# A change to a kernel

A Trainium2 kernel in raw Bass. Each change is traced through the code before it is run; then its result is given, and at the end why.

## The inputs

From the reference program:

~~~python
D_MODEL = 1024
BATCH = 1
SEQ = 256
DEPTH = 2
D_NSA = 512
D_LRU = 512
D_CONV = 512
D_MIX = D_NSA + D_LRU + D_CONV
HEAD_DIM = 64
N_HEADS = D_NSA // HEAD_DIM
N_KV = 2
N_REP = N_HEADS // N_KV
KV_W = N_KV * HEAD_DIM
L_CMP = 32
S_CMP = 16
CMP_HIDDEN = 256
L_SLC = 64
K_SEL = 16
WINDOW = 512
Q_BLOCK = 128
N_BRANCH = 3
ROPE_THETA = 10000.0
LRU_BLOCKS = 8
LRU_BLOCK_W = D_LRU // LRU_BLOCKS
LRU_CONV = 4
LRU_C = 8.0
CONV_K = 31
EPS = 1e-6
NEG = -1e30
FORCE = 1e4
COL_SIZES = (D_NSA, KV_W, KV_W, KV_W, KV_W, KV_W, KV_W, N_HEADS * N_BRANCH,
             D_NSA, D_LRU, D_LRU, D_CONV, D_CONV, D_CONV)
N_IN = D_NSA * 2 + KV_W * 6 + N_HEADS * N_BRANCH + D_LRU * 2 + D_CONV * 3
DEPTH_2 = 1
GRID_W = 64
CTX_LEN = 256
N_MOD = 6
MLA_HEADS = 4
MLA_Q_RANK = 256
MLA_KV_RANK = 128
MLA_NOPE = 128
MLA_ROPE = 64
MLA_V = 128
MLA_QK = MLA_NOPE + MLA_ROPE
ROPE_AXIS = MLA_ROPE // 2
ROPE_BASE = 10000.0
ML_HEADS = 4
ML_QK = 64
ML_V = 128
ML_CHUNK = 64
CONV_W = 3
PEER_HEADS = 8
def setup_inputs(seed=0):
    out = dict(first_inputs(seed))
    for name, value in second_inputs(seed + 1).items():
        if name != "x":
            out[name + "_2"] = value
    return out
def setup_inputs(seed=0):
    import zlib
    import numpy as np
    out = dict(_drawn_inputs(seed))
    spreads = {}
    factors = {'norm_g': 3.872,
     'b_gate': 8.0,
     'cmp_pos': 8.0,
     'lru_b_a': 8.0,
     'lru_b_i': 8.0,
     'conv_dw_b': 3.957,
     'conv_ln_g': 6.725,
     'conv_ln_b': 7.409,
     'final_g': 2.676,
     'b_ada_2': 5.685,
     'g_norm1_2': 8.0,
     'g_cq_2': 8.0,
     'g_ckv_2': 8.0,
     'g_qn_2': 8.0,
     'g_kn_2': 8.0,
     'b_igate_2': 64.0,
     'g_mlstm_2': 64.0,
     'g_norm2_2': 29.051}
    for name, (base, spread) in spreads.items():
        noise = np.random.default_rng([zlib.crc32(name.encode()), seed]).standard_normal(out[name].shape)
        drawn = base * np.exp(spread * noise) if base else spread * noise
        out[name] = __import__('jax').numpy.asarray(drawn.astype(out[name].dtype))
    for name, factor in factors.items():
        out[name] = (out[name] * factor).astype(out[name].dtype)
    return out
~~~

## The kernel

This version passes the check below. Parts that the changes do not touch are left out, as marked.

~~~python
from contextlib import ExitStack
import numpy as np
import concourse.bass as bass
from concourse import mybir
F32 = mybir.dt.float32
I32 = mybir.dt.int32
U32 = mybir.dt.uint32
ALU = mybir.AluOpType
ACT = mybir.ActivationFunctionType
AX = mybir.AxisListType
MUL, ADD, SUB, MAX, MIN = ALU.mult, ALU.add, ALU.subtract, ALU.max, ALU.min
P = 128
# ... lines 13 to 39 left out
SIDE = 32
# ... lines 41 to 73 left out
SIGNALS = {
# ... lines 75 to 81 left out
    "latent_by_dve": ("sT_ready", "ranks_normed", "head_inverse", "heads_normed", "att_max", "att_ready"),
# ... lines 83 to 90 left out
    "summed_by_pe": ("values_done", "att_values", "mix_done"),
# ... lines 92 to 121 left out
    def wait_ge(self, sem, value):
        if self.met.get(sem.name, 0) < value:
            self.engine.wait_ge(sem, value)
            self.met[sem.name] = value
# ... lines 126 to 141 left out
    def tt(self, out, a, b, op, tell=None, settled=True):
# ... lines 143 to 175 left out
    def f(self, out, a, func, tell=None, settled=True, **kw):
        if settled:
            self.settle()
        return self.mark(self.engine.activation(out, a, func, **kw), tell)
# ... lines 180 to 183 left out
    def tt(self, out, a, b, op, tell=None):
# ... lines 185 to 192 left out
class Banks:
# ... lines 194 to 197 left out
    def rotate(self, *rotation):
        self.rotation, self.newest = rotation, -1
# ... lines 200 to 218 left out
class Core:
    def __init__(self, nc, counted):
# ... lines 221 to 228 left out
        tiles = [nc.alloc_psum_tensor(f"bank{i}", [P, 512], F32)[:] for i in range(8)]
        self.banks = Banks(ev, self.pe, tiles)
# ... lines 231 to 233 left out
    def taken(self, *key):
        return self.at(*self.banks.emptied(*key))
# ... lines 236 to 392 left out
def first_tensor(c, m, block, K, l):
# ... lines 394 to 404 left out
    def by_token(name, tt, n=WIDE, l=l):
# ... lines 406 to 498 left out
    def scores(u, qt, i):
        nk = (qt + 1) * P
        banks = [take("scores", l, u + g) for g in range(KV)]
        for b in range(2):
            for g in range(KV):
                pe.mm(banks[g][:, b * T:b * T + nk], qT[g * HD:g * HD + HD, i, qt * P:qt * P + P],
                      kT[g * HD:g * HD + HD, b, 0:nk], tell=filled("scores", l, u + g) if b else None)
    def compressed_scores(u, qt):
        pe.wait_ge(*c.taken("kcT", l))
        banks = [take("c_scores", l, u, g) for g in range(KV)]
# ... lines 509 to 626 left out
    for step in range(STEPS):
        if step < len(UNITS):
# ... lines 629 to 631 left out
            elif g == 0:
                scores(step, qt, i)
# ... lines 634 to 780 left out
    for tt in range(NT):
# ... lines 782 to 809 left out
def first_vector(c, m, block, K, x, l):
# ... lines 811 to 817 left out
        step = {}
# ... lines 819 to 835 left out
    def rotate(tt, out, src, g, i, bank_tell=None, tell=None):
        n = g * i * 32
        shape = [P, g, i, 32]
        c4 = wide(cos[:, tt, :].unsqueeze(1).unsqueeze(1), shape)
        s4 = wide(sin[:, tt, :].unsqueeze(1).unsqueeze(1), shape)
        v1 = r1[:, 0:n].rearrange("p (g i d) -> p g i d", g=g, i=i)
        v2 = r2[:, 0:n].rearrange("p (g i d) -> p g i d", g=g, i=i)
        a, b = src[:, :, :, 0:32], src[:, :, :, 32:64]
        dve.tt(v1, a, c4, MUL)
        dve.tt(v2, b, s4, MUL)
        dve.tt(out[:, :, :, 0:32], v1, v2, SUB)
        dve.tt(v1, b, c4, MUL)
        dve.tt(v2, a, s4, MUL, tell=bank_tell)
        dve.tt(out[:, :, :, 32:64], v1, v2, ADD, tell=tell)
    def one_head(ap):
        return ap.rearrange("p (g i d) -> p g i d", g=KV, d=HD)
    def queries(tt, l=l):
        dve.wait_ge(*full("q", l, tt))
        rotate(tt, qr[:, tt, :].rearrange("p (i g d) -> p g i d", g=KV, d=HD), one_head(tile("q", l, tt)[:, :]), KV, REP,
               emptied("q", l, tt), ("q_rotated", l, tt))
    def compressed_rotated(tt, l=l):
# ... lines 857 to 861 left out
        rotate(tt, kr[:, 0:2, tt, :].rearrange("p b (g d) -> p b g d", d=HD), both[:, :, 0], 2, KV)
        dve.copy(vr[:, 0:2, tt, :].rearrange("p b (g d) -> p b g d", d=HD), both[:, :, 1], tell=emptied("kvc", l, tt))
    if l == 0:
# ... lines 865 to 871 left out
        queries(0)
# ... lines 873 to 902 left out
    queries(1)
# ... lines 904 to 907 left out
    for tt in range(NT):
        dve.wait_ge(*full("kvw", l, tt))
        bank = tile("kvw", l, tt)
        rotate(tt, one_head(kr[:, 2, tt, :]), one_head(bank[:, 0:P]), KV, 1, tell=("kw_rotated", l, tt))
# ... lines 912 to 933 left out
    def scores(u, qt, i, g):
        nk, b0 = (qt + 1) * P, 2 * (u % IN_FLIGHT)
        mask = K["mask2"][:, (NT - 1 - qt) * P:NT * P]
        if HEAD_BEFORE[u] is not None:
            dve.wait_ge(*full("turned", l, HEAD_BEFORE[u]))
        dve.wait_ge(*full("scores", l, u))
        for b in range(2):
            dve.with_total(S[:, b0 + b, 0:nk], tile("scores", l, u)[:, b * T:b * T + nk], mask, -(HD ** -0.5), 3e38,
                           ADD, MIN, mx[:, b0 + b:b0 + b + 1], tell=emptied("scores", l, u) if b else None)
# ... lines 943 to 951 left out
        dve.tt(pc, pc, wide(mc.unsqueeze(2), [P, HEADS, CMP_PAD]), SUB, tell=("c_shifted", l, u))
# ... lines 953 to 1019 left out
        dve.tt(conv, conv, wide(mean.unsqueeze(1), [P, FT, T]), SUB, tell=("conv_centred", l))
# ... lines 1021 to 1081 left out
        elif step in TAPS_AT and step != 3:
# ... lines 1083 to 1090 left out
    for step in range(STEPS):
        if step < len(UNITS):
# ... lines 1093 to 1095 left out
            elif g == 0:
                for e in range(KV):
                    scores(step + e, qt, i, e)
# ... lines 1099 to 1119 left out
    if l + 1 < DEPTH:
        queries(0, l + 1)
# ... lines 1122 to 1124 left out
def first_scalar(c, m, block, x, l):
# ... lines 1126 to 1173 left out
    def scores(u, qt, i, g):
        nk, b0 = (qt + 1) * P, 2 * (u % IN_FLIGHT)
        act.wait_ge(*c.taken("scores", l, u))
        for b in range(2):
            act.f(S[:, b0 + b, 0:nk], S[:, b0 + b, 0:nk], ACT.Exp, bias=mx[:, b0 + b:b0 + b + 1], scale=-1.0,
                  accum_out=sums[:, qt, 1 + b, g * REP + i:g * REP + i + 1],
                  tell=("weights_of_head", l, u) if b else None)
# ... lines 1181 to 1241 left out
    for step in range(STEPS):
        if step < len(UNITS):
            kind, qt, i, g = UNITS[step]
            if kind == "head":
                scores(step, qt, i, g)
# ... lines 1247 to 1270 left out
HEAD_WORK = ([("uq", 0, 0)] + [("ukv", i, i - NT if i >= NT else None) for i in range(TILES)] + [("uq", 1, 1)])
# ... lines 1272 to 1280 left out
def second_memory(nc, stack):
# ... lines 1282 to 1284 left out
    for name, shape, dt in (
            ("h2q", [P, 2, D], F32), ("hT", [P, 2 * KT * T], F32), ("gt2", [P, D], F32), ("w_pq", [P, KT, 2 * P], F32),
            ("keys", [P, 2, P], F32), ("keysT", [P, 2, P], F32), ("qT", [P, 2, P], F32), ("cand", [P, TOPK * TOPK], F32),
            ("rest", [P, TOPK * TOPK], F32), ("hot", [P, TOPK, TOPK], F32), ("diag", [P, BUFS, SIDE], F32),
            ("dot", [P, BUFS], F32), ("act", [P, BUFS], F32), ("spare", [P, 1], F32),
# ... lines 1290 to 1294 left out
def mix_memory(nc, stack, second, cond):
# ... lines 1296 to 1298 left out
    first, later = {}, {}
# ... lines 1300 to 1310 left out
        later[name] = tile(name + "1", shape)
# ... lines 1312 to 1320 left out
    m["fin_g"], m["sq"] = second["h2q"][:, 0], second["h2q"][:, 1]
# ... lines 1322 to 1354 left out
def mix_tensor(c, m, K):
# ... lines 1356 to 1414 left out
    def queries(i):
        view, landed = mix_weight(m, "uq")
        for half in range(2):
            bank = take("uq", i, half)
            pe.wait_ge(*at(*landed))
            for k in range(2):
                pe.mm(bank[:, 0:2 * QK], m["cqT"][:, k, i * P:i * P + P], view[:, k, half * 2 * QK:half * 2 * QK + 2 * QK],
                      start=k == 0, stop=k == 1, tell=filled("uq", i, half) if k else None)
# ... lines 1423 to 1449 left out
    def product(n):
        kind, i, _ = HEAD_WORK[n]
        if kind == "uq":
            queries(i)
        else:
            keys_values(i)
    last = len(HEAD_WORK) - 1
    tile = TileOnTensor(c, m, K, 0)
    product(0)
    product(1)
    fill("v", 2)
    for n in range(last - 1):
        heads_turned(n)
        product(n + 2)
        for work in HEAD_FILL.get(n, ()):
            fill(*work)
        if n == 1:
            columns()
    tile.levels(0)
    tile.lstm_scores(0)
    heads_turned(last - 1)
    pe.wait_ge(*c.taken("nope", last - 1))
    pe.wait_ge(*c.taken("rope", last - 1))
    tile.att_scores(0, 1)
    for h in range(MLA_H):
        if h == 2:
            order = [c.banks.rotation[(c.banks.newest + 1 + i) % 7] for i in range(7)]
            latest = c.banks.where(("att_scores", 0, 3))
            c.banks.rotate(*(bank for bank in order if bank != latest), latest)
        if h + 1 < MLA_H:
            tile.levels(h + 1)
            tile.lstm_scores(h + 1)
        if h == 1:
            tile.att_scores(2, 3)
        for work in TILE_FILL.get(h, ()):
# ... lines 1485 to 1495 stand in the diff
    tile.mix_out(0, range(4))
    tile.lstm_turned(1)
    tile.mix_out(1, range(2))
    tile.mix_out(1, range(2, 4))
    c.banks.rotate(5)
    take("o", 1)
    output_gate(m, c, range(KT // 2))
    c.banks.rotate(2, 3)
def output_gate(m, c, ks):
    view, landed = mix_weight(m, "o")
    bank = c.banks.tile("o", 1)
    c.pe.wait_ge(*c.at(*landed))
    for k in ks:
        c.pe.mm(bank[:, :], m["hT"][:, k, P:2 * P], view[:, k, :], start=k == 0, stop=k == KT - 1,
                tell=c.banks.filled("o", 1) if k == KT - 1 else None)
class TileOnTensor:
    def __init__(self, c, m, K, tt):
        self.c, self.m, self.K, self.tt, self.s = c, m, K, tt, m["tile"][tt]
        self.values, self.out = c.banks.tiles[(4, 6)[tt]], c.banks.tiles[6:8]
    def att_scores(self, *heads):
        c, m, tt = self.c, self.m, self.tt
        banks = [c.banks.take("att_scores", tt, h) for h in heads]
        for bank, h in zip(banks, heads):
            c.pe.mm(bank[:, :], self.s["qnT"][:, h, :], m["knT"][:, h, :], start=True, stop=False)
        for bank, h in zip(banks, heads):
            side = slice((h % 2) * ROPE2, (h % 2) * ROPE2 + ROPE2)
            c.pe.mm(bank[:, :], m["qrT"][side, h // 2, tt * P:tt * P + P], m["krT"][side, h // 2, :], start=False, stop=True,
                    tell=c.banks.filled("att_scores", tt, h))
    def att_turned(self, h):
        c, tt, p_sb = self.c, self.tt, self.s["p_sb"]
        bank = c.banks.take("att_turned", tt, h)
        c.pe.wait_ge(*c.taken("att_scores", tt, h))
# ... lines 1528 to 1530 left out
    def att_values(self, h):
        c, tt, PT = self.c, self.tt, self.s["PT"]
        c.pe.wait_ge(*c.taken("att_turned", tt, h))
        if h == 0 and tt:
            c.banks.leave(6)
        for ch in range(TILES):
            c.pe.mm(self.values[:, h * P:h * P + P], PT[:, h % PT.shape[1], ch * P:ch * P + P], self.m["vm"][:, ch, h, :],
                    start=ch == 0, stop=ch == TILES - 1, tell=("att_values", tt, h) if ch == TILES - 1 else None)
    def attention_turned(self):
        c, tt = self.c, self.tt
# ... lines 1541 to 1546 left out
        c, tt = self.c, self.tt
# ... lines 1548 to 1553 left out
        c, m, tt = self.c, self.m, self.tt
# ... lines 1555 to 1560 left out
        c, tt, W = self.c, self.tt, self.s["W"]
# ... lines 1562 to 1570 left out
        c, tt = self.c, self.tt
# ... lines 1572 to 1577 left out
        c, m, tt = self.c, self.m, self.tt
# ... lines 1579 to 1592 left out
        c, tt = self.c, self.tt
# ... lines 1594 to 1622 left out
def mix_vector(c, m, K, x):
# ... lines 1624 to 1650 left out
    def taken(o):
        dve.wait_ge(*full("qk", o))
        dst = qk_lat[:, o, 1:T + 1] if o < 4 else k_ctx[:, o - 4, 1:T + 1]
        dve.copy(dst, tile("qk", o)[:, 0:T], tell=emptied("qk", o))
# ... lines 1655 to 1737 left out
    dve.tt(E, F, M, ADD, tell=("E_sum", 0))
# ... lines 1739 to 1755 left out
        turn = heads[:, :, NOPE:QK].rearrange("p h (a e d) -> p h a e d", a=2, e=2)
        a, b = turn[:, :, :, 0, :], turn[:, :, :, 1, :]
        shape = [P, MLA_H, 2, 16]
        cos, sin = (wide(K[name][:, rope_tile * 32:rope_tile * 32 + 32].rearrange("p (a d) -> p a d", a=2)
                         .unsqueeze(1), shape) for name in ("cos2", "sin2"))
        dve.tt(r1, a, sin, MUL)
        dve.tt(r2, b, sin, MUL)
        dve.tt(a, a, cos, MUL)
        dve.tt(a, a, r2, SUB)
        dve.tt(b, b, cos, MUL)
        dve.tt(b, b, r1, ADD, tell=("heads_normed", n))
    def head_taken(n):
        kind, i, _ = HEAD_WORK[n]
        dst = m["tile"][i]["qnT"] if kind == "uq" else m["knT"][:, :, i * P:i * P + P]
        dve.wait_ge(*full("nope", n))
        dve.copy(dst, tile("nope", n)[:, :].rearrange("p (h t) -> p h t", h=MLA_H), tell=emptied("nope", n))
    def columns():
        dve.wait_ge(*full("lstm_cols"))
        bank = tile("lstm_cols")[:, 0:(TILES + NT) * ROWS2].rearrange("p (i r) -> p i r", r=ROWS2)
        for d in range(2):
            cols = bank[:, :, d * SIDE:d * SIDE + ML_H]
            dve.copy(m["gcol"][:, d], cols[:, 0:TILES, :])
            dve.copy(m["ecol"][:, :, :, d], cols[:, TILES:, :], tell=emptied("lstm_cols") if d else None)
    t = TileOnVector(c, m, K, x, 0)
    last = len(HEAD_WORK) - 1
    head_mean(0)
    head_norm(0)
    head_rotated(0)
    for n in range(last - 1):
        head_mean(n + 1)
        head_norm(n + 1)
        head_rotated(n + 1)
# ... lines 1788 to 1796 stand in the diff
        if h + 1 < MLA_H:
            t.masked(h + 1)
            t.att_max(h + 1)
        for name, o in TILE_FILL.get(h, ()):
            if name == "gate":
                gate_rows(o)
        if h + 1 < MLA_H:
            t.scored(h + 1)
        if h == 0:
            head_norm(last)
        if h == 1:
            head_rotated(last)
        if h == 2:
            gate_rows(10)
            head_taken(last)
        if h == MLA_H - 1:
            t.lstm_summed(0)
    t.attention_out()
    t.lstm_gated(0)
    gate_rows(11)
    t.lstm_summed(1)
    t.lstm_gated(1)
    t.mixed()
    t.mean_inverse()
    t.normed()
class TileOnVector:
    def __init__(self, c, m, K, x, tt):
        self.c, self.m, self.K, self.x, self.tt, self.s = c, m, K, x, tt, m["tile"][tt]
        self.values, self.out = c.banks.tiles[(4, 6)[tt]], c.banks.tiles[6:8]
    def att_max(self, h):
        c, tt = self.c, self.tt
        at_h = self.m["small"][:, 40 + 2 * (h % 2):42 + 2 * (h % 2)]
        if h >= 2:
            c.dve.wait_ge(*c.taken("att_scores", tt, h - 2))
        c.dve.wait_ge(*c.full("att_scores", tt, h))
        c.dve.total(at_h[:, 0:1], c.banks.tile("att_scores", tt, h)[:, :], MAX)
        c.dve.ts(at_h[:, 1:2], at_h[:, 0:1], -QK ** -0.5, MUL, tell=("att_max", tt, h))
    def attention_out(self):
        c, tt = self.c, self.tt
        den = self.m["att_den"][:, tt, :]
        c.dve.wait_ge(*c.taken("att_scores", tt, MLA_H - 1))
        c.dve.inverse(den, den)
        c.dve.wait_ge(*c.at("att_values", tt, MLA_H - 1))
# ... lines 1840 to 1842 left out
        c, tt, to = self.c, self.tt, self.s["masked"]
# ... lines 1844 to 1849 left out
        c, tt, W = self.c, self.tt, self.s["W"]
# ... lines 1851 to 1860 left out
        c, m, tt, dve = self.c, self.m, self.tt, self.c.dve
# ... lines 1862 to 1877 left out
        c, m, tt, dve = self.c, self.m, self.tt, self.c.dve
# ... lines 1879 to 1884 left out
        c, tt, xn = self.c, self.tt, self.s["xn"]
# ... lines 1886 to 1891 left out
        c, tt, small = self.c, self.tt, self.m["small"]
# ... lines 1893 to 1895 left out
        c, m, tt = self.c, self.m, self.tt
# ... lines 1897 to 1902 left out
        c, tt = self.c, self.tt
        c.dve.wait_ge(*c.at("m_root", "h2", tt))
        c.dve.ts(self.s["xn"], self.x[:, tt, :], self.m["small"][:, 60 + tt:61 + tt], MUL, tell=("h2_normed", tt))
def mix_scalar(c, m, K, x):
# ... lines 1907 to 1958 left out
        act.wait_ge(*at("head_inverse", n))
        act.f(inv, root, ACT.Sqrt, tell=("head_root", n))
    def rope_taken(n):
        kind, i, _ = HEAD_WORK[n]
        dst = m["qrT"] if kind == "uq" else m["krT"]
        act.wait_ge(*full("rope", n))
        act.copy(dst[:, :, i * P:i * P + P], tile("rope", n)[:, 0:2 * P].rearrange("p (h t) -> p h t", h=2),
                 tell=emptied("rope", n))
    def modulation(a):
        act.wait_ge(*full("ada", a))
        if a != 4:
            act.wait_ge(*full("gate", {5: 4, 10: 5, 11: 10}[a]))
        act.copy(m["mod_rows"], tile("ada", a)[:, :], tell=emptied("ada", a))
    last = len(HEAD_WORK) - 1
    product(0)
    head_squares(0)
    act.wait_ge(*at("E_sum", 0))
    act.f(m["E"], m["E"], ACT.Exp, scale=-1.0, tell=("E_ready", 0))
    head_root(0)
    product(1)
    head_squares(1)
    values(2)
    for n in range(last - 1):
        head_root(n + 1)
        rope_taken(n)
        product(n + 2)
        head_squares(n + 2)
        for name, o in HEAD_FILL.get(n, ()):
            if name == "v":
                values(o)
            elif name == "o":
                act.wait_ge(*full("o", o))
# ... lines 1991 to 1998 stand in the diff
    for h in range(MLA_H):
        if h + 1 < MLA_H:
            t.decays(h + 1)
            t.att_exp(h + 1)
        for name, o in TILE_FILL.get(h, ()):
            if name == "ada":
                modulation(o)
        t.att_turned(h)
        t.outputs(h)
        if h == 2:
            modulation(11)
            rope_taken(last)
    t.lstm_root(0)
    t.attention_turned()
    t.lstm_root(1)
    t.lstm_turned(0)
    t.lstm_turned(1)
    t.squares()
    t.root()
class TileOnScalar:
    def __init__(self, c, m, K, x, tt):
        self.c, self.m, self.K, self.x, self.tt, self.s = c, m, K, x, tt, m["tile"][tt]
    def att_exp(self, h):
        c, m, tt, p_sb = self.c, self.m, self.tt, self.s["p_sb"]
        c.act.wait_ge(*c.at("att_max", tt, h))
        if h >= p_sb.shape[1]:
            c.act.wait_ge(*c.full("att_turned", tt, h - p_sb.shape[1]))
        c.act.f(p_sb[:, h % p_sb.shape[1], :], c.banks.tile("att_scores", tt, h)[:, :], ACT.Exp, scale=QK ** -0.5,
                bias=m["small"][:, 41 + 2 * (h % 2):42 + 2 * (h % 2)], accum_out=m["att_den"][:, tt, h:h + 1],
                tell=c.banks.emptied("att_scores", tt, h))
    def att_turned(self, h):
        c, tt, PT = self.c, self.tt, self.s["PT"]
        c.act.wait_ge(*c.full("att_turned", tt, h))
        if h >= PT.shape[1]:
            c.act.wait_ge(*c.at("att_values", tt, h - PT.shape[1]))
        c.act.copy(PT[:, h % PT.shape[1], :], c.banks.tile("att_turned", tt, h)[:, :], tell=c.banks.emptied("att_turned", tt, h))
    def attention_turned(self):
        c, tt = self.c, self.tt
# ... lines 2037 to 2040 left out
        c, m, tt, W = self.c, self.m, self.tt, self.s["W"]
# ... lines 2042 to 2055 left out
        c, tt = self.c, self.tt
# ... lines 2057 to 2060 left out
        c, tt, small = self.c, self.tt, self.m["small"]
# ... lines 2062 to 2064 left out
        c, tt = self.c, self.tt
# ... lines 2066 to 2071 left out
        c, tt = self.c, self.tt
# ... lines 2073 to 2075 left out
        c, tt, small = self.c, self.tt, self.m["small"]
        c.act.wait_ge(*c.at("m_inverse", "h2", tt))
        c.act.f(small[:, 60 + tt:61 + tt], small[:, 58 + tt:59 + tt], ACT.Sqrt, tell=("m_root", "h2", tt))
    def filled(self, to, half):
        c, m, tt = self.c, self.m, self.tt
        c.act.wait_ge(*c.full("h2T", tt, half))
        for k in range(4):
            kt = 4 * half + k
            c.act.f(to[:, kt, tt * P:tt * P + P], c.banks.tile("h2T", tt, half)[:, k * P:k * P + P], ACT.Identity,
                    scale=m["scale2"][:, kt:kt + 1], bias=m["mod"][:, 24 + kt, 0:1],
                    tell=c.banks.emptied("h2T", tt, half) if k == 3 else None)
BUFS, BATCH = TOPK, 4
QUARTERS = P // SIDE
LEAD = 5
TURNS = [(h, 0) for h in range(LEAD)] + [(LEAD - 1, 1)] + [(h, t) for h in range(LEAD, PEER_H) for t in range(NT)]
TURNS += [(h, 1) for h in range(LEAD - 1)]
PER_TURN = BUFS // BATCH
BATCHES = len(TURNS) * PER_TURN
ROOM_AT = {2: 8, 3: 17}
def places_of_batches():
    place, before, latest = [], [], {0: None, 1: None}
    for g in range(BATCHES):
        latest.update({p: None for p, first in ROOM_AT.items() if first == g})
        p = min(latest, key=lambda p: (-1 if latest[p] is None else latest[p], p))
        place.append(p)
        before.append(latest[p])
        latest[p] = g
    return place, before
PLACE, BEFORE = places_of_batches()
FIRST_BATCHES = (slice(0, PER_TURN // 2), slice(PER_TURN // 2, PER_TURN))
LAST_OF = {tile: max(k for k, t in enumerate(TURNS) if t[1] == tile) for tile in range(NT)}
FIRST_OF = {tile: min(k for k, t in enumerate(TURNS) if t[1] == tile) for tile in range(NT)}
def parts_of_batch(g):
    size = 2 if g < ROOM_AT[3] else BATCH
    return [(c, c + size) for c in range(0, BATCH, size)]
# ... lines 2111 to 2117 stand in the diff
def routing_at(half):
    return [(step, k) for k, halves in ROUTING_AT.items() for step, at_half in zip(ROUTING_STEPS, halves) if at_half == half]
def second_tile_at(g):
    work = [("values", g - 1)] if 1 <= g <= MLA_H else []
    work += [("attention", g)] if g < MLA_H else []
    work += [("outputs", g - 4)] if 4 <= g < 4 + ML_H else []
    work += [("levels", g - 3)] if 3 <= g < 3 + ML_H else []
    return work + {5: [("att_out",)], 6: [("att_turn",)], 7: [("out0", 0)], 8: [("out0", 1), ("summed", 0)],
                   9: [("gated", 0), ("summed", 1)], 10: [("turn", 0), ("gated", 1)], 11: [("turn", 1), ("out1", 0)],
                   12: [("out1", 1), ("mixed",)], 13: [("normed",)], 14: [("filled",)], 15: [("quarter", 0)],
                   16: [("quarter", 1)], 17: [("quarter", 2)], 18: [("quarter", 3)]}.get(g, [])
def peer_memory(nc, stack, second, cond):
    def tile(name, shape, dt=F32):
        return stack.enter_context(nc.sbuf_tensor("e_" + name, shape, dt))[:]
    m = dict(second)
    m["uv"] = [tile(f"uv{j}", [P, 2 * D]) for j in range(BUFS)]
    more = tile("h2q1", [P, QUARTERS, D])
    left = second["hT"][:, KT * T:].rearrange("p (c d) -> p c d", c=2)
    m["h2q"] = [[left[:, 0], left[:, 1], second["h2q"][:, 0], second["h2q"][:, 1]], [more[:, c] for c in range(QUARTERS)]]
    m["hT"] = second["hT"][:, 0:KT * T].rearrange("p (k t) -> p k t", k=KT)
    m["scores"] = cond["mod_rows"][:, 0:2 * N_KEYS].rearrange("p (a k) -> p a k", a=2)
    m["fold_w"] = cond["mod_rows"][:, 2 * N_KEYS:].rearrange("p (b n s) -> p b n s", b=2, n=BATCH)
    return m
def peer_tensor(c, m, mix, K):
    pe, at, take, filled = c.pe, c.at, c.banks.take, c.banks.filled
    bank_k, bank_q = c.banks.tiles[0:2]
    acc = [c.banks.tiles[4:6], c.banks.tiles[6:8]]
    hT, ident = m["hT"], K["ident"]
    in_keys = []
    def leave_keys():
        for event in in_keys:
            pe.wait_ge(*at(*event))
    def queries(k):
        tt = TURNS[k][1]
        if key_turn(k) == k:
            pe.wait_ge(*at("w_pq_in", k))
        if k:
            pe.wait_ge(*at("scores_set", k - 1))
        for a in range(2):
            for kt in range(KT):
                if k in (FIRST_OF[0], FIRST_OF[1]) and kt % 4 == 0:
                    pe.wait_ge(*c.taken("h2T", tt, kt // 4))
                pe.mm(bank_q[:, a * P:a * P + P], m["w_pq"][:, kt, a * P:a * P + P], hT[:, kt, tt * P:tt * P + P],
                      start=kt == 0, stop=kt == KT - 1, tell=("queries_done", k) if (a, kt) == (1, KT - 1) else None)
    def scores(k):
        held = keys_held(k)
        pe.wait_ge(*at(f"{held}_in", key_turn(k)))
        pe.wait_ge(*at("qT_set", k))
        for a in range(2):
            pe.mm(bank_q[:, a * P:a * P + P], m["qT"][:, a, :], m[held][:, a, :], tell=("scores_done", k) if a else None)
    def spread(bank, src, tell, batches=slice(0, PER_TURN)):
        bank = bank.rearrange("p (m c) -> p m c", c=QUARTERS)[:, batches]
        by_slot = src.rearrange("p (m s) -> p m s", s=QUARTERS)[:, batches]
        for q in range(QUARTERS):
            for s in range(QUARTERS):
                pe.mm(bank[SIDE * s:SIDE * s + SIDE, :, q], ident[:, q * SIDE:q * SIDE + SIDE], by_slot[:, :, s],
                      skip_group_check=True, tile_position=(0, SIDE * s), tell=tell if q == s == QUARTERS - 1 else None)
# ... lines 2175 to 2189 left out
    def quarter_turned(tt, q):
        tokens = slice(tt * P + q * SIDE, tt * P + q * SIDE + SIDE)
        for half in range(2):
            bank = take("h2q", tt, q, half)
            for k in range(4):
                for s in range(QUARTERS):
                    pe.mm(bank[s * SIDE:s * SIDE + SIDE, k * P:k * P + P], hT[:, 4 * half + k, tokens], ident,
                          skip_group_check=True, tile_position=(0, s * SIDE),
                          tell=filled("h2q", tt, q, half) if (k, s) == (3, QUARTERS - 1) else None)
    def add(g, c0, c1):
        k, batch = divmod(g, PER_TURN)
        tt = TURNS[k][1]
        first, last = (k, batch) == (FIRST_OF[tt], 0), (k, batch) == (LAST_OF[tt], PER_TURN - 1)
# ... lines 2203 to 2205 left out
        pe.wait_ge(*at("diags_set", g, c0))
        work = [(h, n) for h in range(2) for n in range(c0, c1)]
        if g == BATCHES - 1:
            work.sort(key=lambda w: w[1])
        for h, n in work:
# ... lines 2211 to 2214 left out
            if last and (h, n) == (0, BATCH - 1):
                tell = ("sum_done", tt)
            pe.mm(acc[tt][h][n * SIDE:n * SIDE + SIDE, :], m["diag"][:, j, :], m["uv"][j][:, D + h * 512:D + h * 512 + 512],
                  start=first, stop=last, skip_group_check=True, tile_position=(0, n * SIDE), tell=tell)
    def route(steps, *names):
        for step, k in steps:
            if step not in names:
                continue
            if step == "queries":
                queries(k)
            elif step == "scores":
                scores(k)
# ... lines 2227 to 2229 left out
                weights_spread(k)
    first, later = TileOnTensor(c, mix, K, 0), TileOnTensor(c, mix, K, 1)
    def mixers(step, *a):
        if step == "levels":
            later.levels(*a)
            later.lstm_scores(*a)
        elif step == "outputs":
            later.outputs(*a)
        elif step == "att_turn":
            later.attention_turned()
        elif step == "turn":
            later.lstm_turned(*a)
        elif step == "filled":
            later.normed_turned()
    def mixers_after(step, *a):
        if step == "values":
            later.att_values(*a)
        elif step == "attention":
            later.att_turned(*a)
            if a[0] + 1 < MLA_H:
                later.att_scores(a[0] + 1)
        elif step == "out0":
            if a[0] == 0:
                c.banks.rotate(2, 3)
            later.mix_out(0, range(2 * a[0], 2 * a[0] + 2))
        elif step == "out1":
            later.mix_out(1, range(2 * a[0], 2 * a[0] + 2))
        elif step == "quarter":
            quarter_turned(1, *a)
    c.banks.leave(0)
    c.banks.leave(1)
    first.normed_turned()
# ... lines 2262 to 2277 stand in the diff
            mixers(*step)
        one, *others = parts_of_batch(g)
        add(g, *one)
        for step in second_tile_at(g):
            mixers_after(*step)
        route(routing_at(2 * g), "scores", "weights", "queries")
        for more in others:
            add(g, *more)
        route(routing_at(2 * g + 1), "scores", "weights", "queries")
def key_turn(k):
    return k - 1 if k and TURNS[k][0] == TURNS[k - 1][0] else k
LOADED = [k for k in range(len(TURNS)) if key_turn(k) == k]
def keys_held(k):
    return ("keys", "keysT")[LOADED.index(key_turn(k)) % 2]
def load_head(c, m, A, k):
    sp, at = c.sp, c.at
    head, n = TURNS[k][0], LOADED.index(k)
    if n >= 2:
        sp.wait_ge(*at("scores_done", LOADED[n - 1] - 1))
    sp.load(m[keys_held(k)].rearrange("p a n -> p (a n)"), A["keys"][head], f"{keys_held(k)}_in", k)
    if k:
        sp.wait_ge(*at("queries_done", k - 1))
    sp.load(m["w_pq"].rearrange("p k n -> p (k n)"), A["w_pq"][head], "w_pq_in", k)
def peer_sync(c, m, mix, A, x, out):
    sp, at = c.sp, c.at
    sp.wait_ge(*c.full("rope", len(HEAD_WORK) - 1))
    for k in range(len(TURNS)):
        if k == 5:
            sp.wait_ge(*at("mix_done", 1, 0, 1))
            mix_load(c, mix, A, "out1 again")
        if key_turn(k) == k:
            load_head(c, m, A, k)
    for tt in range(NT):
# ... lines 2311 to 2315 left out
def peer_vector(c, m, mix, K, x):
    dve, at = c.dve, c.at
    h2q, bank_k = m["h2q"], c.banks.tiles[0]
# ... lines 2319 to 2339 left out
    def halves(k):
        dve.wait_ge(*at("scores_set", k))
        for a in range(2):
            top16(m["scores"][:, a, :], rest[:, 0:N_KEYS], sv[:, a, :], si[:, a, :])
        dve.settle()
        dve.copy(sif, si, tell=("halves_done", k))
# ... lines 2346 to 2385 left out
        next8(cand, rest, top, pos)
        first_listed(0)
        last8(rest, top, pos)
        dve.tt(gap, top, wide(top[:, 0:1], [P, TOPK]), SUB, tell=("gap_set", 0))
        first_places(1)
        dve.wait_ge(*at("exp_set", 0))
        dve.inverse(total, total)
        dve.ts(top, top, total, MUL, tell=("routed", 0))
        first_listed(1)
    def listed(k):
        dve.wait_ge(*at("list_spread", k))
        spread = bank_k[:, 2 * P + BUFS:2 * P + 2 * BUFS]
        if k == len(TURNS) - 1:
            for half in range(2):
                dve.ts(m["listed_uv"][:, half], spread[:, BUFS - BATCH:BUFS], 2.0, MUL, float(half), ADD)
        dve.copy(m["listed"][:, k % 2], spread, tell=("list_set", k))
    def route(steps, *names):
        for step, k in steps:
            if step not in names:
                continue
            if step == "halves":
                halves(k)
            elif step == "candidates":
                candidates(k)
            elif step == "places":
                places(k)
            elif step == "list":
                listed(k)
    def dots(g, c0, c1):
        tt = TURNS[g // PER_TURN][1]
        for n in range(c0, c1):
            j = PLACE[g] * BATCH + n
# ... lines 2418 to 2425 stand in the diff
    def finish(tt):
        g = LAST_OF[tt] * PER_TURN + PER_TURN - 1
        for h in range(2):
            cols = slice(h * 512, h * 512 + 512)
            dve.wait_ge(*(at(f"uv_free{PLACE[g]}1", g) if h else at("sum_done", tt)))
            dve.tt(h2q[tt][0][:, cols], acc[tt][h], m["gt2"][:, cols], MUL, tell=("x_scaled", tt, h))
            if (tt, h) != (NT - 1, 0):
# ... lines 2433 to 2439 stand in the diff
        elif step == "summed":
            later.lstm_summed(*a)
        elif step == "gated":
            later.lstm_gated(*a)
        elif step == "normed":
            later.mean_inverse()
    def mixers_after(step, *a):
        if step == "levels":
            later.masked(*a)
        elif step == "normed":
            later.normed()
    def mixers_late(step, *a):
        if step == "levels":
            later.scored(*a)
        elif step == "mixed":
            later.mixed()
    dve.fill(m["spare"], 0.0, tell=("spare_set", 0))
# ... lines 2457 to 2462 stand in the diff
        for step in second_tile_at(g):
            mixers(*step)
        route(routing_at(2 * g), "list")
        if not others:
            route(routing_at(2 * g), "halves", "candidates", "places")
        for step in second_tile_at(g):
            mixers_after(*step)
        if others:
            route(routing_at(2 * g), "halves", "candidates", "places")
        for more in others:
            dots(g, *more)
            for step in second_tile_at(g):
                mixers_late(*step)
        route(routing_at(2 * g + 1), "halves", "candidates", "places")
        if g == (LAST_OF[0] + 1) * PER_TURN:
            finish(0)
    finish(1)
def peer_scalar(c, m, mix, K, x):
    act, at = c.act, c.at
    bank_k, bank_q = c.banks.tiles[0:2]
    def queries(k):
        act.wait_ge(*at("queries_done", k))
        if k:
            act.wait_ge(*at("scores_done", k - 1))
        act.copy(m["qT"], bank_q[:, 0:2 * P].rearrange("p (a t) -> p a t", a=2), tell=("qT_set", k))
    def scores(k):
        act.wait_ge(*at("scores_done", k))
        if k:
            act.wait_ge(*at("halves_done", k - 1))
        act.copy(m["scores"], bank_q[:, 0:2 * P].rearrange("p (a k) -> p a k", a=2), tell=("scores_set", k))
    def soft(k):
        act.wait_ge(*at("gap_set", k))
        act.f(m["best"][:, k % 2], m["gap"], ACT.Exp, accum_out=m["norm"][:, k % 2:k % 2 + 1], tell=("exp_set", k))
# ... lines 2496 to 2498 left out
    def gelu(g, c0, c1):
        cols = slice(PLACE[g] * BATCH + c0, PLACE[g] * BATCH + c1)
        act.wait_ge(*at("dots_set", g, c0))
        act.f(m["act"][:, cols], m["dot"][:, cols], ACT.Gelu, tell=("gelu_set", g, c0))
        if BEFORE[g] is not None:
            for half in range(c0 // 2, (c1 + 1) // 2):
                act.wait_ge(*at(f"uv_free{PLACE[g]}{half}", BEFORE[g]))
        for n in range(c0, c1):
            j = PLACE[g] * BATCH + n
            act.f(m["diag"][:, j, :], m["fold_w"][:, g % 2, n, :], ACT.Copy, scale=m["act"][:, j:j + 1], settled=n == c0,
                  tell=("diags_set", g, c0) if n == c1 - 1 else None)
    def folded(g):
        k, batch = divmod(g, PER_TURN)
        for n in range(BATCH):
            slot = batch * BATCH + n
            act.f(m["fold_w"][:, g % 2, n, :], K["fold"], ACT.Copy, scale=m["weight"][:, k % 2, slot:slot + 1], settled=n == 0)
    def quarter_set(tt, q):
        for half in range(2):
            act.wait_ge(*c.full("h2q", tt, q, half))
            act.copy(m["h2q"][tt][q][:, half * 512:half * 512 + 512], c.banks.tile("h2q", tt, q, half),
                     tell=c.banks.emptied("h2q", tt, q, half))
    def route(steps, *names):
        for step, k in steps:
            if step not in names:
                continue
            if step == "copied":
                queries(k)
            elif step == "scored":
                scores(k)
            elif step == "candidates":
                soft(k)
            elif step == "weighted":
# ... lines 2531 to 2537 stand in the diff
        elif step == "levels":
            later.decays(*a)
        elif step == "att_turn":
            later.attention_turned()
        elif step == "summed":
            later.lstm_root(*a)
        elif step == "turn":
            later.lstm_turned(*a)
        elif step == "normed":
            later.root()
        elif step == "filled":
            later.filled(m["hT"], 0)
            later.filled(m["hT"], 1)
    def mixers_late(step, *a):
        if step == "attention":
            later.att_turned(*a)
        elif step == "mixed":
            later.squares()
        elif step == "quarter":
            quarter_set(1, *a)
# ... lines 2558 to 2574 stand in the diff
        route(routing_at(2 * g), "copied")
        for step in sorted(second_tile_at(g), key=lambda step: step[0] != "levels"):
            mixers(*step)
        route(routing_at(2 * g), "scored", "candidates", "weighted")
        if second_tile_at(g) or any(step == "candidates" for step, _ in routing_at(2 * g)):
            act.f(m["spare"], m["spare"], ACT.Gelu)
        for more in others:
            gelu(g, *more)
        for step in second_tile_at(g):
            mixers_late(*step)
        route(routing_at(2 * g + 1), "copied", "scored", "candidates", "weighted")
        if g + 1 < BATCHES:
            folded(g + 1)
def peer_gpsimd(c, m, A, x):
    pool, at = c.pool, c.at
    halves = A["experts"].rearrange("n (a d) -> (n a) d", a=2)
    def fetch(to, rows, of, *tell):
        ins = c.nc.gpsimd.indirect_dma_start(out=to, out_offset=None, in_=rows, in_offset=bass.IndirectOffsetOnAxis(ap=of, axis=0))
        c.events.tell(ins, *tell, by=16)
    for g in range(BATCHES):
        if g in (0, PER_TURN // 2):
            pool.wait_ge(*at("list_set", 0, 2 * g // PER_TURN))
        elif g % PER_TURN == 0:
            pool.wait_ge(*at("list_set", g // PER_TURN))
        for n in range(BATCH):
            if BEFORE[g] is None and PLACE[g] == 1 and n == 0:
                pool.wait_ge(*c.full("o", 1))
            if BEFORE[g] is None and PLACE[g] == 2 and n == 0:
                pool.wait_ge(*at("att_values", 1, MLA_H - 1))
            if BEFORE[g] is None and PLACE[g] == 2 and n == BATCH - 1:
                pool.wait_ge(*c.full("lstm_scores", 1, ML_H - 1))
            if BEFORE[g] is None and PLACE[g] == 3 and n == 0:
                pool.wait_ge(*c.taken("h2T", 1, 1))
            if BEFORE[g] is not None:
                pool.wait_ge(*at(f"uv_free{PLACE[g]}{n // 2}", BEFORE[g]))
            j, slot = PLACE[g] * BATCH + n, g % PER_TURN * BATCH + n
            if g < BATCHES - 1:
                fetch(m["uv"][j], A["experts"], m["listed"][:, g // PER_TURN % 2, slot:slot + 1], f"uv_in{j}", g)
            else:
                fetch(m["uv"][j][:, 0:D], halves, m["listed_uv"][:, 0, n:n + 1], f"uv_in{j}", g)
    for n in range(BATCH):
        j = PLACE[BATCHES - 1] * BATCH + n
        fetch(m["uv"][j][:, D:2 * D], halves, m["listed_uv"][:, 1, n:n + 1], f"v_in{j}", BATCHES - 1)
    cols = slice(0, 512)
    pool.wait_ge(*at("x_scaled", NT - 1, 0))
    pool.tt(x[:, NT - 1, cols], x[:, NT - 1, cols], m["h2q"][NT - 1][0][:, cols], ADD, tell=("x_final_by_pool", NT - 1, 0))
# ... lines 2621 to 2623 left out
def parts_of(nc, keep, A, out, counted):
# ... lines 2625 to 2651 left out
    c.banks.rotate(0, 1, 2, 3, 7)
# ... lines 2653 to 2661 left out
    c.banks.rotate(*(bank for bank in (0, 1, 2, 3, 5, 6, 7) if bank != held), held)
# ... lines 2663 to 2721 left out
~~~

## The check

Each version is built for the chip and then run in the instruction-level simulator with its race detector on. The run must end, and the outputs must be finite and agree with the reference within bounds. A version can fail by a data race, a semaphore race, a deadlock, NaN or inf, wrong values, a read of memory that it has not written, or a refusal by the build. The simulator fills memory that was never written with NaN and refuses most reads of bytes that still belong to an earlier tile. The race detector takes semaphore waits and drains, with what follows from them, as order. Queue order serves between TensorE's matmuls and transposes, except in the row-tile case below; on another engine it does not order a compute instruction's write after an earlier compute instruction's read, whatever the distance. It also counts as data races, when nothing orders them, two engines on one PSUM bank and 32-partition quadrant, reads included; two matmuls from different row tiles of one tiling mode into one bank and quadrant; and two Pool instructions in which different Q7 cores both read or both write the same 16 partitions, the cores being counted from each operand's start partition. A wait on an engine's compute instruction covers its earlier compute instructions. Most reads of SBUF or PSUM bytes last written under another tensor's name are refused, padding included.

## Change 1, to the kernel above

~~~diff
--- before.py
+++ after.py
@@ -1485,11 +1485,13 @@
             fill(*work)
         tile.att_turned(h)
         tile.outputs(h)
-        tile.att_values(h)
+        if h != 2:
+            tile.att_values(h)
         for work in TILE_LATE.get(h, ()):
             fill(*work)
         if h == 2:
             heads_turned(last)
+            tile.att_values(h)
     c.banks.rotate(0, 1, 2, 3, 5)
     tile.attention_turned()
     tile.lstm_turned(0)
@@ -1788,9 +1790,9 @@
         head_taken(n)
         if n == 1:
             columns()
+    head_taken(last - 1)
     head_mean(last)
     t.masked(0)
-    head_taken(last - 1)
     t.att_max(0)
     t.scored(0)
     for h in range(MLA_H):
@@ -1991,8 +1993,8 @@
                 act.f(m["tile"][o]["o_gate"], tile("o", o)[:, :], ACT.Tanh, scale=0.5, tell=emptied("o", o))
             elif name == "ada":
                 modulation(o)
+    rope_taken(last - 1)
     head_root(last)
-    rope_taken(last - 1)
     t = TileOnScalar(c, m, K, x, 0)
     t.decays(0)
     t.att_exp(0)
@@ -2111,7 +2113,7 @@
 def last_part(g):
     return g, parts_of_batch(g)[-1][0]
 ROUTING_STEPS = ("queries", "copied", "scores", "scored", "halves", "candidates", "places", "list", "weights", "weighted")
-ROUTING_AT = {1: (None, None, None, None, 0, 1, 2, 4, 6, 7), 2: (4, 6, 6, 7, 8, 9, 10, 12, 13, 14),
+ROUTING_AT = {1: (None, None, None, None, None, 0, 1, 2, 4, 5), 2: (4, 6, 6, 7, 8, 9, 10, 12, 13, 14),
               FIRST_OF[1]: (28, 30, 30, 31, 31, 32, 33, 34, 36, 37)}
 for turn in range(3, len(TURNS)):
     ROUTING_AT.setdefault(turn, tuple(8 * turn - 14 + i for i in (0, 2, 2, 3, 4, 5, 6, 8, 10, 11)))
@@ -2262,16 +2264,19 @@
     queries(0)
     scores(0)
     output_gate(mix, c, range(KT // 2, KT))
-    for q in range(QUARTERS - 1):
-        quarter_turned(0, q)
+    queries(1)
+    quarter_turned(0, 0)
     first_list_spread(0)
+    scores(1)
     first_list_spread(1)
     weights_spread(0)
-    quarter_turned(0, QUARTERS - 1)
-    queries(1)
-    scores(1)
+    quarter_turned(0, 1)
+    c.banks.rotate(7)
+    later.att_scores(0)
+    c.banks.rotate(2, 3)
+    quarter_turned(0, 2)
+    quarter_turned(0, 3)
     c.banks.rotate(2, 3, 7)
-    later.att_scores(0)
     for g in range(BATCHES):
         route(routing_at(2 * g), "list")
         for step in second_tile_at(g):
@@ -2418,8 +2423,8 @@
             dve.wait_ge(*at(f"uv_in{j}", g))
             if n == c0 and BEFORE[g] is not None:
                 dve.wait_ge(*at("gelu_set", *last_part(BEFORE[g])))
-            if g // PER_TURN == FIRST_OF[tt] and n == c0:
-                dve.wait_ge(*c.taken("h2q", tt, QUARTERS - 1, 1))
+            if g // PER_TURN == FIRST_OF[tt]:
+                dve.wait_ge(*c.taken("h2q", tt, n, 1))
             u = m["uv"][j][:, 0:D]
             dve.mark(c.nc.vector.tensor_tensor_reduce(u, u, h2q[tt][n], 1.0, 0.0, MUL, ADD, m["dot"][:, j:j + 1]),
                      ("dots_set", g, c0) if n == c1 - 1 else None)
@@ -2433,7 +2438,7 @@
                 dve.tt(x[:, tt, cols], x[:, tt, cols], h2q[tt][0][:, cols], ADD, tell=("x_final", tt, h))
     first, later = TileOnVector(c, mix, K, x, 0), TileOnVector(c, mix, K, x, 1)
     def mixers(step, *a):
-        if step == "attention":
+        if step == "attention" and a[0]:
             later.att_max(*a)
         elif step == "att_out":
             later.attention_out()
@@ -2457,6 +2462,8 @@
     first.filled(m["hT"], 1)
     halves(0)
     first_turn()
+    halves(1)
+    later.att_max(0)
     for g in range(BATCHES):
         one, *others = parts_of_batch(g)
         dots(g, *one)
@@ -2531,7 +2538,7 @@
                 weighted(k)
     first, later = TileOnScalar(c, mix, K, x, 0), TileOnScalar(c, mix, K, x, 1)
     def mixers(step, *a):
-        if step == "attention":
+        if step == "attention" and a[0]:
             later.att_exp(*a)
         elif step == "outputs":
             later.outputs(*a)
@@ -2558,17 +2565,20 @@
     first.filled(m["hT"], 0)
     queries(0)
     scores(0)
-    for q in range(QUARTERS - 1):
-        quarter_set(0, q)
-    soft(0)
     act.wait_ge(*c.full("o", 1))
     act.f(mix["tile"][1]["o_gate"], c.banks.tile("o", 1)[:, :], ACT.Tanh, scale=0.5, tell=c.banks.emptied("o", 1))
+    queries(1)
+    quarter_set(0, 0)
+    soft(0)
+    scores(1)
     weighted(0)
-    quarter_set(0, QUARTERS - 1)
-    queries(1)
-    scores(1)
+    quarter_set(0, 1)
+    folded(0)
+    quarter_set(0, 2)
+    later.att_exp(0)
+    quarter_set(0, 3)
     act.wait_ge(*at("spare_set", 0))
-    folded(0)
+    act.f(m["spare"], m["spare"], ACT.Gelu)
     for g in range(BATCHES):
         one, *others = parts_of_batch(g)
         gelu(g, *one)
~~~

### Trace

1. Hunks in order.
 - PE mix: `att_values(2)` (bank 4) moves behind `heads_turned(last)`.
 - DVE: `head_taken(last - 1)` moves before `head_mean(last)` and `masked(0)`.
 - ACT: `rope_taken(last - 1)` moves before `head_root(last)`.
 - `ROUTING_AT[1]`: halves leaves the loop; candidates, places, list, weights, weighted sit at 0, 1, 2, 4, 5.
 - PE peer: `queries(1)` and `scores(1)` (bank 1) move forward; `att_scores(0)` of tile 1 goes to bank 7; quarters use banks 2 and 3.
 - `dots`: one wait per quarter n.
 - DVE and ACT: `attention` 0 leaves the loop; `halves(1)`, `att_max(0)` and `att_exp(0)` precede it.
 - ACT prologue reordered; one Gelu on `spare` added.

2. Can `att_values(2)` hang? It waits for `taken("att_turned", 0, 2)`, emptied by ACT at h=2 before `modulation(11)` and `rope_taken(last)`. `heads_turned(last)` needs `heads_normed` from DVE `head_rotated(last)` at h=1. No ACT wait for `att_values(0, 2)` comes before `att_turned(3)`, in h=3. `att_values` takes no rotating bank, so the bank sequence is unchanged. No cycle.

3. Can the early `head_taken(last - 1)` hang? PE issues `levels(0)`, `lstm_scores(0)`, then `heads_turned(last - 1)`. That needs `heads_normed` for last-1, told in the DVE loop's last trip (`head_rotated(n + 1)`, n=last-2). Its ACT root, `head_root(last - 1)`, is also in the loop. The two takes before it are the tile's, and reusing one of those takes a full turn of seven banks, so DVE need not first run `masked(0)`. Then `head_mean(last)` frees ACT's `head_root(last)`, behind `rope_taken(last - 1)`, which waits only for that PE step. The order is acyclic on the printed lines.

4. Bank 1 in the prologue. `queries(1)` waits `scores_set` 0, so ACT has read the turn-0 scores. ACT `queries(1)` tells `qT_set` 1; PE `scores(1)` waits for it before overwriting. `w_pq_in` 1 needs `queries_done` 0 only, and `keysT` is a separate buffer. ACT `scores(1)` waits `halves_done` 0 before writing `m["scores"]`. Closed by those waits.

5. Cycle check across the prologue.
 - PE: queries 1, quarter 0, list 0, scores 1, list 1, weights 0, quarter 1, att_scores 0, quarters 2 and 3.
 - ACT: o_gate, queries 1, quarter 0, soft 0, scores 1, weighted 0, quarter 1, folded, quarter 2, att_exp 0, quarter 3.
 - DVE: halves 0, first_turn, halves 1, att_max 0.
 `soft(0)` needs `gap_set`, which follows `first_listed(0)`, served by PE's list 0 ahead of scores 1. `first_listed(1)` is served by list 1. `halves(1)` needs ACT scores 1, and `att_max(0)` needs PE `att_scores(0)`, which wants only earlier ACT work. `att_exp(0)` follows. No ring forms.

6. Is bank 7 free? Tile 0's `out` was in `tiles[6:8]`, read by DVE `mixed()`. PE `first.normed_turned()` needs tile 0's `h2_normed`, told after `mixed()`. `take` handles the previous rotating holder. `rotate(2, 3)` restarts at bank 2, where `take` waits on quarter 1's copy.

7. Loop banks. After `rotate(2, 3, 7)`: g=0 turned 0 in 2, scores 1 in 3; g=1 turned 1 in 7 (held by scores 0, emptied by `att_exp(0)`), scores 2 in 2; g=2 turned 2 in 3, scores 3 in 7. The sequence is the former one shifted by one. Does tile 1's output at g=7 meet a live bank 7? The body of `mix_out` is left out. Rotating takes up to g=7 are emptied by ACT or DVE steps that need nothing later from PE, so a wait there cannot hang.

8. Aliases of `h2q[0]`. `left` is the upper half of `hT`, which earlier PE matmuls may still read. PE finishes `output_gate` before `quarter_turned(0, 0)`, and `quarter_set` waits on `full("h2q", ...)`. The Trainium skill says matmuls complete in program order, so the write is behind the reads.

9. `dots`. At g=0, n=0 and 1 wait for quarters 0 and 1, and the second part waits for 2 and 3; each reads `h2q[0][n]`. The half-1 event covers half 0. For tile 1, g=20..23 do likewise, with quarters made at g=15..18. Every operand is covered.

10. Routing of turn 1. `candidates(1)` at half 0 rewrites `gap` and related buffers; could turn 0's routing still be reading? `dots(0, 0, 2)` came first and waited for `taken("h2q", 0, 1, 1)`. ACT tells that after `weighted(0)`, which consumes the spread weights. Ordered through ACT. ACT's `soft(1)` at g=0 runs after `gelu(0, 0)`, whose dots DVE finished before `candidates(1)`, so `exp_set` 1 arrives.

11. Places at half 1, list at 2. PE at g=1 writes bank 0; ACT's read in `weighted(0)` precedes `diags_set(0, 0)`, awaited by `add(0, ...)`. `listed(1)` reads during DVE g=1. `weights_spread(1)` at g=2 comes after `add(2, 0, 2)`, whose diags need `dots(2)`, after `listed(1)`. No conflict on bank 0. `weighted(1)` ends g=2, ahead of `folded(4)` at the end of g=3. `weights` 1 and `queries(2)` share half 4 but use banks 0 and 1.

12. `halves(1)` reuses `sv`, `si`, `sif` and `rest`. It stands on DVE behind all of `first_turn`, whose later ops and semaphore waits follow the last reads. `top16` itself is left out. `scores(2)` still waits `halves_done` 1.

13. `att_max(0)` and `att_exp(0)` for tile 1. `small[:, 40:42]` was last read by ACT for tile 0, h=2, long covered by later waits. The loop guards `a[0]` drop exactly one call on each engine, so none is doubled. `spare` is written after `spare_set`. The homes of tile 1's `p_sb` and `o_gate` are left out, but both writes move only a short way.

14. Forecast. No fault was reached. The riskiest new access is `candidates(1)` at half 0 over turn 0's routing buffers, closed by `dve.wait_ge(*c.taken("h2q", tt, n, 1))` with n=1 behind `weighted(0)`. Next is bank 7 in the prologue, closed by the `h2_normed` chain and `take`. The version is expected to pass, with doubt left for the unseen aliases.

Verdict before the run: it passes the check (chance of passing: 82 in 100).

### Result

The version passed the check. It also gave the right result on a Trainium2 chip.

## Why change 1 passed

A near version deadlocked:

~~~text
DeadlockException: Deadlock detected!
simulate(): machine quiescent with 40 timeline(s) still parked — deadlock:
  Core 0: DVE waits for PE, PE waits for ACT, ACT waits for DVE.
  Core 0: DVE is stuck at I-7315 (EventSemaphore, just before kernel.py:159): keys_by_pe (Sem155) is 4 and must be >= 5. PE I-5368 (Matmult, kernel.py:134) would add 1, but comes 47 instructions after I-5319, where PE is stuck; 60 more i
~~~

From that version to this one:

~~~diff
--- before.py
+++ after.py
@@ -2267,9 +2267,9 @@
     queries(1)
     quarter_turned(0, 0)
+    first_list_spread(0)
     scores(1)
-    quarter_turned(0, 1)
-    first_list_spread(0)
     first_list_spread(1)
     weights_spread(0)
+    quarter_turned(0, 1)
     c.banks.rotate(7)
     later.att_scores(0)
@@ -2569,9 +2569,9 @@
     act.f(mix["tile"][1]["o_gate"], c.banks.tile("o", 1)[:, :], ACT.Tanh, scale=0.5, tell=c.banks.emptied("o", 1))
     queries(1)
+    quarter_set(0, 0)
     soft(0)
-    quarter_set(0, 0)
     scores(1)
+    weighted(0)
     quarter_set(0, 1)
-    weighted(0)
     folded(0)
     quarter_set(0, 2)
~~~

The tightest place is the prologue ring of PE, ACT and DVE. In DVE's `first_turn`, `first_listed(0)` stands before the op with `tell=("gap_set", 0)`, and ACT's `soft(0)` waits for `gap_set`. So PE must reach `first_list_spread(0)` without needing anything ACT does after `soft(0)`.

The near version put `quarter_turned(0, 1)` before `first_list_spread(0)` on PE, and `soft(0)` before `quarter_set(0, 0)` on ACT. Quarters rotate over banks 2 and 3, and each `take`s two, so quarter 1 needs the banks that `quarter_set(0, 0)` empties. PE waits for ACT, ACT in `soft(0)` for DVE, and DVE for PE's list spread. The message prints that ring: DVE waits for `keys_by_pe` 5, which I-5368 would add, 47 instructions after I-5319, where PE is stuck. Likely I-5319 is the first matmul of quarter 1 and I-5368 the end of the list spread; neither is named.

Here PE issues `first_list_spread(0)` before `scores(1)` and quarter 1, and of ACT `scores(1)` needs only `qT_set` 1, told before `soft(0)`; its other wait is for the key load. ACT also runs `quarter_set(0, 0)` before `soft(0)`. Either move alone likely breaks the ring; not run. The rule comes from the code's in-order waits and the message.

The trace in hindsight. The forecast was right. Step 5 decided it: it set out the three orders and noted that `gap_set` follows `first_listed(0)`, served by "PE's list 0 ahead of scores 1". It did not name the bank edge, that quarter 1's `take` needs `quarter_set(0, 0)`, which made the near version hang. Step 3 rested on left-out take counts, step 6 on left-out bodies, steps 7 and 12 on the unseen `mix_out` and `top16`, and step 13 on unseen homes of `p_sb` and `o_gate`. The pass settles these for the simulator, and the chip run gave the right result as well.

To carry over. When bank-rotating work is moved ahead of a producer in a prologue, check that the engine emptying those banks does so before any wait that leads, through a third engine, back to that producer.
